# A change to a kernel

A Trainium2 kernel in raw Bass. Each change is traced through the code before it is run; then its result is given, and at the end why.

## The inputs

From the reference program:

~~~python
D_MODEL = 1024
BATCH = 1
SEQ = 256
DEPTH = 1
HEAD_DIM = 64
DSA_GROUPS = ((128, 1), (512, 4), (2048, 16))
DSA_HEADS_PER_GROUP = 4
DSA_HEADS = DSA_HEADS_PER_GROUP * len(DSA_GROUPS)
MOBA_HEADS = 8
MOBA_BLOCK = 256
MOBA_TOPK = 3
MOBA_Q_CHUNK = 64
D_FF = ((8 * D_MODEL // 3 + 127) // 128) * 128
DSA_WIDTH = DSA_HEADS * HEAD_DIM
MOBA_WIDTH = MOBA_HEADS * HEAD_DIM
DSA_OUT = DSA_HEADS_PER_GROUP * HEAD_DIM
IN_WIDTH = 3 * DSA_WIDTH + 3 * MOBA_WIDTH + 2 * D_MODEL
EPS = 1e-6
NEG = -1e30
f32 = jnp.float32
DEPTH_2 = 2
N_Q_A = 16
N_KV_A = 2
GROUP_A = N_Q_A // N_KV_A
WINDOW = 128
BLOCK = 128
N_H_B = 16
ROT_DIM = HEAD_DIM // 4
ROPE_THETA = 500000.0
D_FF_2 = -(-8 * D_MODEL // (3 * 256)) * 256
N_MIXERS = 2
N_A = (DEPTH_2 + 1) // 2
N_B = DEPTH_2 // 2
QKV_A = (N_Q_A + 2 * N_KV_A) * HEAD_DIM
QKV_B = 3 * N_H_B * HEAD_DIM
_drawn_inputs = setup_inputs
def setup_inputs(seed=0):
    out = dict(first_inputs(seed))
    for name, value in second_inputs(seed + 1).items():
        if name != "x":
            out[name + "_2"] = value
    return out
def setup_inputs(seed=0):
    import zlib
    import numpy as np
    out = dict(_drawn_inputs(seed))
    spreads = {}
    factors = {'norm_ffn1': 5.695,
     'norm_mix': 6.612,
     'norm_ffn2': 7.26,
     'norm_final': 2.768,
     'ada_b_2': 3.764,
     'norm1_g_2': 4.204,
     'q_norm_a_2': 8.0,
     'k_norm_a_2': 8.0,
     'sinks_a_2': 32.297,
     'norm2_g_2': 6.08}
    for name, (base, spread) in spreads.items():
        noise = np.random.default_rng([zlib.crc32(name.encode()), seed]).standard_normal(out[name].shape)
        drawn = base * np.exp(spread * noise) if base else spread * noise
        out[name] = __import__('jax').numpy.asarray(drawn.astype(out[name].dtype))
    for name, factor in factors.items():
        out[name] = (out[name] * factor).astype(out[name].dtype)
    return out
~~~

## The kernel

This version passes the check below. Parts that the changes do not touch are left out, as marked.

~~~python
from contextlib import ExitStack
import numpy as np
import concourse.bass as bass
from concourse import mybir
F32 = mybir.dt.float32
F32R = mybir.dt.float32r
I32 = mybir.dt.int32
ALU = mybir.AluOpType
ACT = mybir.ActivationFunctionType
AX = mybir.AxisListType
P = 128
T = 256
D = 1024
C = D // P
HD = 64
F = 2816
PAIRS = F // T
EPS = 1e-6
RING = 5
EXTRA = 2
AHEAD = 4
UNIT = 2048
HALF = D // 2
FFN_UNITS = 3 * PAIRS
SEG = 384
# ... lines 26 to 34 left out
BASE, TOTAL = {}, 0
for _name, _n in STAGES:
    BASE[_name] = TOTAL
    TOTAL += _n
def plan_slots():
# ... lines 40 to 43 left out
    last, loads = [-1] * (RING + EXTRA), [0] * (RING + EXTRA)
    slot, before, count = [], [], []
    for u in range(TOTAL):
        name, i = stage_of[u]
# ... lines 48 to 55 stand in the diff
        last[s] = u
        loads[s] += u > 0
# ... lines 58 to 65 stand in the diff
    H_BASE[_name] = _t
    _t += _n
X_STAGES = ["ffn0", "w_out", "ffn1", "wo_a", "ffn2", "wo_b", "ffn3"]
# ... lines 69 to 79 left out
SHIFT, SCALE, GATE = (0, 3), (1, 4), (2, 5)
# ... lines 81 to 86 left out
C_IDENT, C_ONES, C_TRI, C_INVF, C_EPS = 0, 128, 256, 384, 392
# ... lines 88 to 110 left out
def head_rows(h):
    return slice((h % 2) * HD, (h % 2) * HD + HD)
def attention_jobs_1():
# ... lines 114 to 118 left out
        jobs.append((True, segs, i // 2))
    for m in range(4):
        segs = [(18 + m, 22 + m, 26 + m, head_rows(h), head_rows(h), head_rows(h), 0, -8.0 * sb[h])
# ... lines 122 to 132 stand in the diff
SCORES, TURNED = 2, 5
PV = ((1,), (1, 0))
GQA_STEPS = 21
# ... lines 136 to 138 left out
def program(nc, inp, out):
    with ExitStack() as ctx:
        def sb(name, shape, dt=F32):
            return ctx.enter_context(nc.sbuf_tensor(name, shape, dt))
        def sem(name):
            return ctx.enter_context(nc.semaphore(name))
# ... lines 145 to 149 left out
        h_hi_t = sb("h_hi_t", [P, C, T], F32R)
        h_lo_t = sb("h_lo_t", [P, C, T], F32R)
# ... lines 152 to 169 left out
        arena = sb("arena", [P, 4 + 46 * T + 4 * 3 * SEG])
        def overlay(name, first, shape, dt=F32):
            return nc.alloc_sbuf_tensor_at(name, shape, dt, offset=at + 4 * first)
# ... lines 173 to 180 stand in the diff
        hid_lo = overlay("hid_lo", 10 * T, [P, 2, 2 * T], F32R)
        final_g = overlay("final_g", 14 * T, [P, D])
        raw_extra = [overlay(f"raw_extra{i}", (18 + 16 * i) * T, [P, UNIT]) for i in range(EXTRA)]
# ... lines 184 to 207 left out
        ps = ctx.enter_context(nc.psum_tensor("ps", [P, 8, 512], F32))
        vec_t, ada_bT = vecs[:, 0:64], vecs[:, 64:64 + 96]
        ident, ones = const[:, C_IDENT:C_IDENT + P], const[:, C_ONES:C_ONES + P]
        tri = const[:, C_TRI:C_TRI + P]
# ... lines 212 to 214 left out
        def tok(t):
            return slice(t * P, (t + 1) * P)
        def half(h):
# ... lines 218 to 222 left out
        hi_ready, lo_ready, unit_done = sem("hi_ready"), sem("lo_ready"), sem("unit_done")
        ada_used = sem("ada_used")
        ident_in, const_in, dist_in, mask2_in = sem("ident_in"), sem("const_in"), sem("dist_in"), sem("mask2_in")
        x_loaded, vec_loaded = [sem(f"x_loaded{i}") for i in range(2)], sem("vec_loaded")
        cond_in, sinks_in, pos_in, final_in = sem("cond_in"), sem("sinks_in"), sem("pos_in"), sem("final_in")
        gate_in = [sem(f"gate_in{i}") for i in range(2)]
        cond_ready, zero_set = sem("cond_ready"), sem("zero_set")
        x_new, x_mul, x_final = sem("x_new"), sem("x_mul"), sem("x_final")
        sq_ready, std_ready, rstd_ready, xn_ready = sem("sq_ready"), sem("std_ready"), sem("rstd_ready"), sem("xn_ready")
        tx_done, h_hi, h_lo, h_mod = sem("tx_done"), sem("h_hi"), sem("h_lo"), sem("h_mod")
        gu0_done, silu_done, hid_done = sem("gu0_done"), sem("silu_done"), sem("hid_done")
        hidT_done, hidhi_done, hidlo_done = sem("hidT_done"), sem("hidhi_done"), sem("hidlo_done")
# ... lines 235 to 241 stand in the diff
        A = [{n: sem(f"at_{n}") for n in ("scores", "moved", "max", "nmax", "exp", "rcp", "probs", "turned", "copied",
                                          "pv", "out")}]
        G = {n: sem(f"gq_{n}") for n in ("unit0", "square", "sum", "log", "root", "gained", "spun", "tok", "keyed", "scaled",
                                         "values", "turn", "turned", "scores", "front", "below", "sink", "exp", "flip",
                                         "copied", "pv", "den", "rec", "y", "yturn", "ones")}
        S = {n: sem(f"st_{n}") for n in ("z", "zm", "abs", "e", "ln", "sp", "c", "ex", "a", "pv", "out")}
        block = ctx.enter_context(nc.Block())
        def wait(eng, s, n):
            if n > 0:
                eng.wait_ge(s, n)
# ... lines 252 to 255 left out
        def h_count(n, t, c):
            order = ((0, 0), (1, 0), (0, 1), (1, 1)) if n == 0 else ((0, 0), (0, 1), (1, 0), (1, 1))
            return H_BASE[f"norm{n}"] + 4 * order.index((t, c // 4)) + c % 4 + 1
# ... lines 259 to 282 left out
        def _(sp):
            def load(u):
# ... lines 285 to 288 left out
                    return
                if u == BASE["ffn2"] + 1:
                    sp.wait_ge(G["turn"], 6)
# ... lines 292 to 299 stand in the diff
            sp.dma_start(vecs[:, :], inp["vecs"]).then_inc(vec_loaded, 16)
            load(0)
            sp.dma_start(x[:, 1, :], inp["x"].rearrange("(t p) d -> p t d", p=P)[:, 1, :]).then_inc(x_loaded[1], 16)
            for u in range(1, TOTAL):
                if u == BASE["ffn1"] + 8:
                    sp.wait_ge(h_lo, H_BASE["merged"])
                    sp.dma_start(final_g[:, :], inp["final_g"].partition_broadcast(P)).then_inc(final_in, 16)
                    sp.wait_ge(A[0]["moved"], 8)
                    sp.dma_start(const[:, C_DIST:C_DIST + 2 * SEG], inp["masks"]).then_inc(mask2_in, 16)
# ... lines 309 to 332 left out
        def _(act):
# ... lines 334 to 346 left out
            def hi(u):
                if u >= TOTAL:
                    return
                act.wait_ge(w_loaded[SLOT[u]], LOADS[u])
                act.activation(w_hi[SLOT[u]], raw[SLOT[u]], ACT.Copy).then_inc(hi_ready, 1)
            tables = []
            def load_table(function):
                tables.append(function)
                act.activation(table[:, len(tables):len(tables) + 1], table[:, 0:1], function)
# ... lines 356 to 367 left out
            def norm_hi(n, t, h):
                for c in range(4 * h, 4 * h + 4):
                    if n in UNSHIFTED:
                        act.wait_ge(tx_done, TX_BASE[n] + 2 * t + h + 1)
                        src = ps[:, 4 + 2 * t + h, (c % 4) * P:(c % 4 + 1) * P]
                        act.activation(h_hi_t[:, c, tok(t)], src, ACT.Copy, scale=vec_t[:, 8 * n + c:8 * n + c + 1]) \
                            .then_inc(h_hi, 1)
                    else:
                        act.wait_ge(h_mod, HM_BASE[n] + C * t + c + 1)
                        act.activation(h_hi_t[:, c, tok(t)], xn[:, t, c * P:(c + 1) * P], ACT.Copy).then_inc(h_hi, 1)
# ... lines 378 to 455 left out
            def rows_then(stage, n):
                u0 = BASE[stage]
# ... lines 458 to 471 left out
            def split_hi(name, src, n, s, count):
                act.wait_ge(s, count)
                for c in range(n):
                    act.activation(h_hi_t[:, y_tile(n, c), :], src(c), ACT.Copy).then_inc(h_hi, 1)
            def copy_out(stage, j, bank, tile, function=ACT.Copy):
                u = BASE[stage] + j
# ... lines 478 to 484 stand in the diff
                act.activation(qkv[:, tile:tile + 2, :].rearrange("p e (t n) -> p t e n", t=2),
                               ps[:, bank, :].rearrange("p (t e n) -> p t e n", t=2, e=2), ACT.Copy) \
                    .then_inc(proj_out, 1)
                hi(u + AHEAD)
            def attention(k, jobs):
                a = A[k]
                def exps(j):
                    joint, segs, _ = jobs[j]
# ... lines 493 to 495 left out
                    if joint:
                        act.activation(soft[:, b, 0:n, 0:P], soft[:, b, 0:n, 0:P], ACT.Exp, bias=stat[:, b, 4:5],
                                       scale=0.125, accum_out=stat[:, b, 8:9])
                        act.activation(soft[:, b, 0:n, P:SEG], soft[:, b, 0:n, P:SEG], ACT.Exp, bias=stat[:, b, 6:7],
                                       scale=0.125, accum_out=stat[:, b, 10:11]).then_inc(a["exp"], 1)
                        return
                    for s in range(n):
                        act.activation(soft[:, b, s, 0:P], soft[:, b, s, 0:P], ACT.Exp, bias=stat[:, b, 4 + s:5 + s],
                                       scale=0.125, accum_out=stat[:, b, 8 + s:9 + s])
                        i = act.activation(soft[:, b, s, P:SEG], soft[:, b, s, P:SEG], ACT.Exp,
                                           bias=stat[:, b, 6 + s:7 + s], scale=0.125,
# ... lines 507 to 514 left out
                def copy_y(j):
                    joint, segs, dst = jobs[j]
                    bank = PV[k][j % len(PV[k])]
                    act.wait_ge(a["pv"], j + 1)
                    for s in range(1 if joint else len(segs)):
                        src_rows, rows_ = segs[s][4], segs[s][5]
                        i = act.activation(qkv[rows_, dst, :], ps[src_rows, bank, s * T:(s + 1) * T], ACT.Copy)
                    i.then_inc(a["out"], 1)
                def step(t):
                    if 0 <= t - 2 < len(jobs):
                        copy_probs(t - 2)
                    if t < len(jobs):
                        exps(t)
                    if t >= 3:
                        copy_y(t - 3)
# ... lines 530 to 573 stand in the diff
                act.activation(sin_t[:, :, 0:8], rope[:, 3], ACT.Sin, scale=-1.0).then_inc(rope_a, 1)
                act.activation(cos_t[:, :, 8:16], rope[:, 4], ACT.Sin).then_inc(rope_a, 1)
                act.activation(cos_t[:, :, 0:8], rope[:, 4], ACT.Sin).then_inc(rope_a, 1)
            def gqa():
                u0, v0 = BASE["qkv_a"], BASE["wo_a"]
# ... lines 579 to 629 left out
                def y_hi(k):
                    t, o = k // 2, k % 2
                    act.wait_ge(G["yturn"], k + 1)
                    act.activation(h_hi_t[:, 4 * o:4 * o + 4, tok(t)], ps[:, 0, :].rearrange("p (m n) -> p m n", m=4),
                                   ACT.Copy).then_inc(h_hi, 1)
# ... lines 635 to 725 left out
            hi(3)
            act.wait_ge(cond_in, 16)
            act.activation(cond[:, :], cond[:, :], ACT.Silu).then_inc(cond_ready, 1)
# ... lines 729 to 736 stand in the diff
                    split_hi("y1", lambda c: qkv[:, c if c < 2 else 16 + c, :], 6, A[0]["out"], 8)
                if n < W_IN_VALUES:
                    copy_values("w_in", n, W_IN_BANKS[n], 2 * W_IN_ORDER[n])
# ... lines 740 to 743 left out
                if n == 18:
                    act.wait_ge(proj_out, 18)
                    act.activation(qkv[:, 30:36, :], qkv[:, 30:36, :], ACT.Sigmoid).then_inc(gates_ready, 1)
            for j in range(2):
                hi(BASE["w_up"] + j + AHEAD)
            for c in range(C):
                act.wait_ge(merge_m, c // 2 + 1)
                act.activation(h_hi_t[:, c, :], qkv[:, 30 + c, :], ACT.Copy).then_inc(h_hi, 1)
            hi(BASE["w_up"] + 2 + AHEAD)
            rows_then("w_out", 2)
# ... lines 754 to 763 stand in the diff
            V = nc.vector
            def lo(u):
                if u >= TOTAL:
                    return
                dve.wait_ge(hi_ready, u + 1)
                V.tensor_tensor(w_lo[SLOT[u]], raw[SLOT[u]], w_hi[SLOT[u]].bitcast(F32), ALU.subtract) \
                    .then_inc(lo_ready, 1)
# ... lines 771 to 841 left out
            def norm_mul(n, t, h):
                gain, shift = shifted[n]
                dve.wait_ge(tx_done, TX_BASE[n] + 2 * t + h + 1)
                for c in range(4 * h, 4 * h + 4):
                    V.tensor_scalar(xn[:, t, c * P:(c + 1) * P], turned_x(t, h, c), gain[:, c:c + 1], shift[:, c:c + 1],
                                    ALU.mult, ALU.add).then_inc(h_mod, 1)
            def norm_sub(n, t, h):
                for c in range(4 * h, 4 * h + 4):
                    dve.wait_ge(h_hi, h_count(n, t, c))
                    V.tensor_tensor(h_lo_t[:, c, tok(t)], xn[:, t, c * P:(c + 1) * P],
                                    h_hi_t[:, c, tok(t)].bitcast(F32), ALU.subtract).then_inc(h_lo, 1)
# ... lines 853 to 982 left out
            def split_lo(name, src, n, tiles=None):
                for c in range(n) if tiles is None else tiles:
                    dve.wait_ge(h_hi, H_BASE[name] + c + 1)
                    h = y_tile(n, c)
                    V.tensor_tensor(h_lo_t[:, h, :], src(c), h_hi_t[:, h, :].bitcast(F32), ALU.subtract) \
                        .then_inc(h_lo, 1)
# ... lines 989 to 1172 left out
                def y_lo(k):
                    t, o = k // 2, k % 2
                    dve.wait_ge(h_hi, H_BASE["y2"] + k + 1)
                    V.tensor_tensor(h_lo_t[:, 4 * o:4 * o + 4, tok(t)], ps[:, 0, :].rearrange("p (m n) -> p m n", m=4),
                                    h_hi_t[:, 4 * o:4 * o + 4, tok(t)].bitcast(F32), ALU.subtract).then_inc(h_lo, 1)
# ... lines 1178 to 1250 left out
            def stick():
                mask = dist(1)
                def masked(j):
# ... lines 1254 to 1286 stand in the diff
                if c < 3:
                    dve.wait_ge(first_hi, c + 1)
                else:
                    dve.wait_ge(hi_ready, 1)
                cols = slice(c * 512, (c + 1) * 512)
                V.tensor_tensor(w_lo[0][:, cols], raw[0][:, cols], w_hi[0][:, cols].bitcast(F32), ALU.subtract) \
                    .then_inc(first_lo if c < 3 else lo_ready, 1)
# ... lines 1294 to 1318 left out
            ffn(1, 2, 4, factor=0.5)
            dve.wait_ge(sinks_in, 48)
            V.tensor_scalar(sinks_neg[:, :], sinks[:, :], -1.0, None, ALU.mult)
# ... lines 1322 to 1331 stand in the diff
            TE = nc.tensor
            def three(dst, slot, cols, x_hi, x_lo, start, last):
                wh, wl = w_hi[slot][:, cols], w_lo[slot][:, cols]
                TE.matmul(dst, wh, x_hi, start=start, stop=False, skip_group_check=True)
                TE.matmul(dst, wh, x_lo, start=False, stop=False, skip_group_check=True)
                return TE.matmul(dst, wl, x_hi, start=False, stop=last, skip_group_check=True)
            def three_wide(dst, x_hi, x_lo, slot, cols, start, last):
                wh, wl = w_hi[slot][:, cols], w_lo[slot][:, cols]
# ... lines 1340 to 1354 stand in the diff
                    for n in range(C):
                        i = three(ps[:, bank + n // 2, (n % 2) * T:(n % 2 + 1) * T], SLOT[u],
                                  slice(k * D + n * P, k * D + n * P + P), x_hi(k), x_lo(k),
                                  first and k == 0 and n % 2 == 0, last and k == 1)
                i.then_inc(unit_done, 1)
            def turn_x(n, t):
# ... lines 1361 to 1372 left out
            def wide_rows(units, t, h, x_hi, x_lo, k_of, first, last):
                for j, u in enumerate(units):
                    for k in range(2):
                        i = three_wide(ps[:, 4 + 2 * t + h, :], x_hi(k_of[j] + k, t), x_lo(k_of[j] + k, t), SLOT[u],
# ... lines 1377 to 1398 stand in the diff
                    u = ffn_gate(f, p) + part
                    if t == 0 and u > 0:
                        pe.wait_ge(lo_ready, u + 1)
# ... lines 1402 to 1404 left out
                    for c in range(4 * part, 4 * part + 4):
                        if p == 0:
                            pe.wait_ge(h_lo, h_count(n, t, c))
# ... lines 1408 to 1504 left out
                down(p, 1, 1, True).then_inc(unit_done, 1)
            def rows_parts(stage, name, then):
                u0 = BASE[stage]
                h_of = lambda k, t: h_hi_t[:, k, tok(t)]
                l_of = lambda k, t: h_lo_t[:, k, tok(t)]
                def rows(t, j, h):
                    if h == 0:
                        pe.wait_ge(lo_ready, u0 + j + 1)
# ... lines 1513 to 1519 stand in the diff
                    elif t == 1 and h == 1:
                        i.then_inc(unit_done, 1)
                def second_half():
# ... lines 1523 to 1528 left out
            def rows_stage(stage, name, then):
                rows, second_half = rows_parts(stage, name, then)
                for j in range(4):
                    for h in range(2):
                        rows(0, j, h)
                second_half()
            def attention(k, jobs):
# ... lines 1536 to 1554 left out
                def pv(j):
                    joint, segs, _ = jobs[j]
                    pe.wait_ge(a["copied"], j + 1)
                    wait(pe, a["out"], j + 1 - len(PV[k]))
                    bank = PV[k][j % len(PV[k])]
                    for s, seg in enumerate(segs):
                        at_, v = 0 if joint else s * T, seg[2]
# ... lines 1562 to 1566 left out
                def step(t):
                    if t < len(jobs):
                        scores(t)
                    if 0 <= t - 3 < len(jobs):
                        pv(t - 3)
                    if 0 <= t - 2 < len(jobs):
                        turn(t - 2)
                return step
            def gqa():
# ... lines 1576 to 1590 stand in the diff
                    t, o = PREPS[e]
                    wait(pe, G["turned"], e)
                    if e == 5:
                        pe.wait_ge(h_lo, H_BASE["y2"] + 1)
# ... lines 1595 to 1741 left out
            def stick():
                def z(j):
                    pe.wait_ge(proj_out, 23 + PASS + 2 * (j // 2) + 2)
# ... lines 1745 to 1753 stand in the diff
                    pe.wait_ge(S["sp"], j + 1)
# ... lines 1755 to 1789 stand in the diff
                TE.matmul(ps[:, 0, 0:P], ident, ident, start=True, stop=True)
            turn_x(0, 1)
            ffn(0, 0, 1)
            pe.wait_ge(const_in, 16)
            value_pass("w_in", 1)
            step = attention(0, attention_jobs_1())
# ... lines 1796 to 1807 left out
            for j in range(3):
# ... lines 1809 to 1818 left out
                for b in range(4):
# ... lines 1820 to 1824 left out
                    i.then_inc(up_done if b < 3 else unit_done, 1)
            rows_stage("w_out", "merged", 2)
            ffn(1, 2, 4)
# ... lines 1828 to 1834 stand in the diff
    from concourse.bass_utils import run_bass_kernel_spmd as _run
    def arr(name, i=None):
        a = np.asarray(inputs[name])
# ... lines 1838 to 1841 left out
    def rows(name, i=0):
        w = arr(name, i)
        return w.reshape(w.shape[0] // T, 2, P, D).transpose(0, 2, 1, 3).reshape(-1, P, UNIT)
    def gate_up(gate, up, i):
        two = np.stack([arr(gate, i).reshape(2, 4, P, PAIRS, T), arr(up, i).reshape(2, 4, P, PAIRS, T)], 4)
        return two.transpose(3, 0, 2, 1, 4, 5).reshape(PAIRS, 2, P, UNIT)
    def ffn(gate, up, down, i):
        gu, d = gate_up(gate, up, i), rows(down, i)
        parts = [gu[0]]
# ... lines 1851 to 1861 stand in the diff
    vecs = np.concatenate([np.concatenate(gains).reshape(64, P), arr("ada_b_2").reshape(96, P)])
    arrays = {"x": arr("x", 0), "c": arr("c_2", 0), "positions": np.ascontiguousarray(arr("positions_2", 0).reshape(2, P).T),
              "ada_b": arr("ada_b_2"),
# ... lines 1865 to 1869 left out
    inp = {name: nc.dram_tensor(f"in_{name}", a.shape, mybir.dt.from_np(a.dtype), kind="ExternalInput").ap()
# ... lines 1871 to 1875 left out
~~~

## The check

Each version is built for the chip and then run in the instruction-level simulator with its race detector on. The run must end, and the outputs must be finite and agree with the reference within bounds. A version can fail by a data race, a semaphore race, a deadlock, NaN or inf, wrong values, a read of memory that it has not written, or a refusal by the build. The simulator fills memory that was never written with NaN and refuses most reads of bytes that still belong to an earlier tile.

## Change 1, to the kernel above

~~~diff
--- before.py
+++ after.py
@@ -48,8 +48,14 @@
         allowed = list(range(RING))
         if name.startswith("ffn") and (name == "ffn0" or i >= 1) and not 26 <= i <= 30:
             allowed += [RING, RING + 1]
-        if name in ("ffn1", "ffn2", "ffn3") and i in (1, 2):
+        elif name in ("ffn2", "qkv_b", "wo_b", "ffn3"):
+            allowed += [RING + 1]
+        if name == "ffn3" and i >= 1:
+            allowed = list(range(RING + EXTRA))
+        if name in ("ffn1", "ffn2") and i in (1, 2):
             allowed = [RING + i - 1]
+        if name == "ffn3" and i == 1:
+            allowed = [RING]
         s = min(allowed, key=lambda k: (last[k], k))
         slot.append(s)
         before.append(last[s])
@@ -58,8 +64,7 @@
         count.append(16 * loads[s])
     return slot, before, count
 SLOT, HELD, LOADS = plan_slots()
-EXTRA_FIRST = {u: name for name in ("ffn1", "ffn3")
-               for u in [min(u for u in range(BASE[name], BASE[name] + FFN_UNITS) if SLOT[u] >= RING)]}
+EXTRA_FIRST = min(u for u in range(BASE["ffn1"], TOTAL) if SLOT[u] >= RING)
 H_BASE, _t = {}, 0
 for _name, _n in [("norm0", 16), ("norm1", 16), ("y1", 6), ("merged", 8), ("norm2", 16), ("norm4", 16),
                   ("y2", 4), ("norm5", 16), ("norm6", 16), ("y3", 8), ("norm7", 16)]:
@@ -122,11 +127,9 @@
                 for h in (2 * m, 2 * m + 1)]
         jobs.append((False, segs, 18 + m))
     return jobs
-STICK_AFTER = [5, 6, 7, 8, 9, 10, 11]
-STREAM_BANKS = (0, 7)
 PASS = 4
 W_IN_BANKS = [0, 1, 2, 3, 0, 1, 2, 0, 1, 2, 1] + [0] * 11 + [2]
-W_IN_ORDER = [6, 7, 8, 13, 14, 0, 1, 2, 3, 4, 5, 9, 11, 10, 12] + list(range(15, 23))
+W_IN_ORDER = [6, 7, 13, 14, 8, 0, 1, 2, 3, 4, 5, 9, 11, 10, 12] + list(range(15, 23))
 W_IN_VALUES = 5
 QKV_B_ORDER = [8, 9, 10, 11, 0, 4, 1, 5, 2, 6, 3, 7]
 DSA_FIRST = 10
@@ -173,8 +176,8 @@
         qkv = overlay("qkv", 0, [P, 46, T])
         soft = overlay("soft", 46 * T, [P, 3, 3, SEG])
         probT = overlay("probT", 46 * T + 9 * SEG, [P, 3, SEG])
-        z_buf = overlay("z_buf", 46 * T, [P, 4, 2, SEG])
-        sp_buf = overlay("sp_buf", 46 * T + 8 * SEG, [P, 2, 2, SEG])
+        z_bufs = [overlay(f"z_buf{i}", (56 if i == 3 else 24 + 3 * i) * T, [P, 2, SEG]) for i in range(4)]
+        sp_buf = overlay("sp_buf", 50 * T, [P, 2, 2, SEG])
         hid = overlay("hid", 0, [P, 2, 2, T])
         silu_g = overlay("silu_g", 4 * T, [P, 2, T])
         hid_hi = overlay("hid_hi", 6 * T, [P, 2, 2 * T], F32R)
@@ -235,7 +238,7 @@
         acc_done = sem("acc_done")
         proj_out = sem("proj_out")
         mod_ps, mod_read, mod_bias, modg_done = sem("mod_ps"), sem("mod_read"), sem("mod_bias"), sem("modg_done")
-        up_done = sem("up_done")
+        up_done, value_done = sem("up_done"), sem("value_done")
         gates_ready, merge_a, merge_b, merge_m = sem("gates_ready"), sem("merge_a"), sem("merge_b"), sem("merge_m")
         rope_v, rope_s, rope_a = sem("rope_v"), sem("rope_s"), sem("rope_a")
         stored = sem("stored")
@@ -292,8 +295,10 @@
                     sp.wait_ge(G["sum"], 6)
                 elif u == BASE["ffn2"] + 2:
                     sp.wait_ge(G["pv"], 16)
-                elif u in EXTRA_FIRST:
-                    sp.wait_ge(h_lo, H_BASE[{"ffn1": "merged", "ffn3": "y3"}[EXTRA_FIRST[u]]] + 8)
+                elif u == EXTRA_FIRST:
+                    sp.wait_ge(h_lo, H_BASE["merged"] + 8)
+                elif u == BASE["ffn3"] + 1:
+                    sp.wait_ge(S["pv"], 8)
                 wait(sp, unit_done, HELD[u] + 1)
                 sp.dma_start(raw[SLOT[u]], inp["w"][u]).then_inc(w_loaded[SLOT[u]], 16)
             sp.dma_start(const[:, 0:P], inp["const"][:, 0:P]).then_inc(ident_in, 16)
@@ -478,7 +483,15 @@
                 act.wait_ge(unit_done, u + 1)
                 act.activation(qkv[:, tile:tile + 2, :], ps[:, bank, :].rearrange("p (c n) -> p c n", c=2),
                                function).then_inc(proj_out, 1)
-                hi(u + AHEAD)
+                if stage == "w_in":
+                    hi(u + AHEAD)
+            def copy_wide(stage, t, g, tile):
+                if t == 0:
+                    act.wait_ge(value_done, 2 * (stage == "qkv_b") + g + 1)
+                else:
+                    act.wait_ge(unit_done, BASE[stage] + 2 * g + 2)
+                act.activation(qkv[:, tile:tile + 4, tok(t)], ps[:, 2 * t + g, :].rearrange("p (e n) -> p e n", e=4),
+                               ACT.Copy).then_inc(proj_out, 1)
             def copy_values(stage, j, bank, tile):
                 u = BASE[stage] + j
                 act.wait_ge(unit_done, u + 1)
@@ -530,44 +543,116 @@
                 return step
             def stick():
                 act.preload_act_table_set("natural_log_exp_and_others")
-                def log_sum(j):
-                    act.wait_ge(S["zm"], j + 1)
-                    if j >= 2:
-                        act.wait_ge(S["c"], j - 1)
-                    act.activation(sp_buf[:, j % 2], z_buf[:, j % 4], ACT.Abs).then_inc(S["abs"], 1)
-                    act.wait_ge(S["abs"], j + 1)
-                    act.activation(sp_buf[:, j % 2], sp_buf[:, j % 2], ACT.Exp, scale=-1.0).then_inc(S["e"], 1)
-                    act.wait_ge(S["e"], j + 1)
-                    act.activation(sp_buf[:, j % 2], sp_buf[:, j % 2], ACT.Ln, bias=1.0).then_inc(S["ln"], 1)
+                def log_sum(j, part):
+                    z, sp_ = z_bufs[j % 4][:, :, :], sp_buf[:, j % 2]
+                    if part == 0:
+                        act.wait_ge(S["zm"], j + 1)
+                        wait(act, S["c"], j - 1)
+                        act.activation(sp_, z, ACT.Abs).then_inc(S["abs"], 1)
+                    elif part == 1:
+                        act.wait_ge(S["abs"], j + 1)
+                        act.activation(sp_, sp_, ACT.Exp, scale=-1.0).then_inc(S["e"], 1)
+                    else:
+                        act.wait_ge(S["e"], j + 1)
+                        act.activation(sp_, sp_, ACT.Ln, bias=1.0).then_inc(S["ln"], 1)
                 def weights(j):
                     act.wait_ge(S["ex"], j + 1)
-                    act.activation(z_buf[:, j % 4], z_buf[:, j % 4], ACT.Exp).then_inc(S["a"], 1)
+                    act.activation(z_bufs[j % 4][:, :, :], z_bufs[j % 4][:, :, :], ACT.Exp).then_inc(S["a"], 1)
                 def copy_y(j):
                     act.wait_ge(S["pv"], j + 1)
                     for s in range(2):
-                        i = act.activation(qkv[head_rows(s), j, :], ps[head_rows(s), 5, s * T:(s + 1) * T], ACT.Copy)
+                        i = act.activation(qkv[head_rows(s), j, :], ps[head_rows(s), 6, s * T:(s + 1) * T], ACT.Copy)
                     i.then_inc(S["out"], 1)
-                def step(t):
-                    if t < 8:
-                        log_sum(t)
-                    if 0 <= t - 3 < 8:
-                        copy_y(t - 3)
-                for n in range(PASS):
-                    copy_values("qkv_b", n, n, 16 + 2 * n)
-                for n in range(PASS, 12):
-                    t = STICK_AFTER.index(n) if n in STICK_AFTER else None
-                    if t is not None and t >= 2:
-                        weights(t - 2)
-                    copy_out("qkv_b", n, STREAM_BANKS[n % 2], 8 * (n % 2) + 2 * ((n - PASS) // 2))
-                    if t is not None:
-                        step(t)
-                for t in range(len(STICK_AFTER), 11):
-                    if t - 2 < 8:
-                        weights(t - 2)
-                    step(t)
-                    for c in (range(t - 2) if t == len(STICK_AFTER) else (t - 3,)):
-                        act.wait_ge(S["out"], c + 1)
-                        act.activation(h_hi_t[:, c, :], qkv[:, c, :], ACT.Copy).then_inc(h_hi, 1)
+                def y_hi(j):
+                    act.wait_ge(S["out"], j + 1)
+                    act.activation(h_hi_t[:, j, :], qkv[:, j, :], ACT.Copy).then_inc(h_hi, 1)
+                def copy_qk(n):
+                    copy_out("qkv_b", n, 4 + n % 2, 8 * (n % 2) + 2 * ((n - PASS) // 2))
+                u0, v0 = BASE["qkv_b"], BASE["wo_b"]
+                hi(u0 + 4)
+                hi(u0 + 5)
+                norm_hi(6, 1, 0)
+                norm_hi(6, 1, 1)
+                copy_wide("qkv_b", 0, 0, 16)
+                copy_wide("qkv_b", 0, 1, 20)
+                copy_wide("qkv_b", 1, 0, 16)
+                hi(u0 + 6)
+                hi(u0 + 7)
+                copy_wide("qkv_b", 1, 1, 20)
+                hi(u0 + 8)
+                hi(u0 + 9)
+                copy_qk(4)
+                hi(u0 + 10)
+                copy_qk(5)
+                hi(u0 + 11)
+                copy_qk(6)
+                hi(v0)
+                copy_qk(7)
+                log_sum(0, 0)
+                copy_qk(8)
+                log_sum(0, 1)
+                log_sum(1, 0)
+                log_sum(1, 1)
+                log_sum(0, 2)
+                log_sum(1, 2)
+                hi(v0 + 1)
+                copy_qk(9)
+                hi(v0 + 2)
+                log_sum(2, 0)
+                log_sum(2, 1)
+                hi(v0 + 3)
+                log_sum(2, 2)
+                weights(0)
+                log_sum(3, 0)
+                log_sum(3, 1)
+                copy_qk(10)
+                copy_y(0)
+                log_sum(3, 2)
+                weights(1)
+                log_sum(4, 0)
+                log_sum(4, 1)
+                log_sum(4, 2)
+                copy_y(1)
+                copy_qk(11)
+                y_hi(0)
+                weights(2)
+                hi(v0 + 4)
+                log_sum(5, 0)
+                log_sum(5, 1)
+                log_sum(5, 2)
+                weights(3)
+                y_hi(1)
+                copy_y(2)
+                y_hi(2)
+                log_sum(6, 0)
+                log_sum(6, 1)
+                log_sum(6, 2)
+                copy_y(3)
+                y_hi(3)
+                log_sum(7, 0)
+                log_sum(7, 1)
+                log_sum(7, 2)
+                weights(4)
+                weights(5)
+                copy_y(4)
+                weights(6)
+                y_hi(4)
+                copy_y(5)
+                y_hi(5)
+                weights(7)
+                copy_y(6)
+                load_table(ACT.Sqrt)
+                y_hi(6)
+                copy_y(7)
+                y_hi(7)
+                hi(v0 + 5)
+                hi(v0 + 6)
+                norm_root(7, 0)
+                norm_hi(7, 0, 0)
+                norm_hi(7, 0, 1)
+                hi(v0 + 7)
+                norm_root(7, 1)
+                load_table(ACT.Silu)
             def sincos():
                 act.wait_ge(rope_v, 7)
                 act.activation(sin_t[:, :, 8:16], rope[:, 3], ACT.Sin).then_inc(rope_a, 1)
@@ -729,8 +814,16 @@
             ffn(0, 0, 1)
             norm_hi(1, 1, 0)
             norm_hi(1, 1, 1)
+            copy_wide("w_in", 0, 0, 12)
+            hi(BASE["w_in"] + 4)
+            copy_wide("w_in", 0, 1, 26)
+            copy_wide("w_in", 1, 0, 12)
+            hi(BASE["w_in"] + 5)
+            hi(BASE["w_in"] + 6)
+            copy_wide("w_in", 1, 1, 26)
+            hi(BASE["w_in"] + 7)
             step = attention(0, attention_jobs_1())
-            for n in range(23):
+            for n in range(PASS, 23):
                 u = BASE["w_in"] + n
                 if n == 22:
                     act.wait_ge(unit_done, u + 1)
@@ -754,10 +847,7 @@
             ffn(1, 2, 4)
             gqa()
             ffn(2, 5, 6)
-            norm_hi(6, 1, 0)
-            norm_hi(6, 1, 1)
             stick()
-            rows_then("wo_b", 7)
             ffn(3, 7, None)
         @block.vector
         def _(dve):
@@ -1254,33 +1344,80 @@
                     dve.wait_ge(S["z"], j + 1)
                     wait(dve, S["pv"], j - 3)
                     for s in range(2):
-                        i = V.scalar_tensor_tensor(z_buf[:, j % 4, s, :], ps[:, 1 + s, 0:SEG], 0.125, mask,
+                        i = V.scalar_tensor_tensor(z_bufs[j % 4][:, s, :], ps[:, s, 0:SEG], 0.125, mask,
                                                    ALU.mult, ALU.add)
                     i.then_inc(S["zm"], 1)
                 def softplus(j):
                     dve.wait_ge(S["ln"], j + 1)
-                    V.scalar_tensor_tensor(sp_buf[:, j % 2], z_buf[:, j % 4], 0.0, sp_buf[:, j % 2],
+                    V.scalar_tensor_tensor(sp_buf[:, j % 2], z_bufs[j % 4][:, :, :], 0.0, sp_buf[:, j % 2],
                                            ALU.max, ALU.add).then_inc(S["sp"], 1)
                 def exponent(j):
                     dve.wait_ge(S["c"], j + 1)
-                    V.tensor_tensor(z_buf[:, j % 4], z_buf[:, j % 4], ps[:, 3:5, 0:SEG], ALU.subtract) \
-                        .then_inc(S["ex"], 1)
-                def step(t):
-                    if 0 <= t - 2 < 8:
-                        exponent(t - 2)
-                    if 0 <= t - 1 < 8:
-                        softplus(t - 1)
-                    if t < 8:
-                        masked(t)
-                for n in range(12):
-                    u = BASE["qkv_b"] + n
-                    if n in STICK_AFTER:
-                        step(STICK_AFTER.index(n))
-                    lo(u + AHEAD)
-                for t in range(len(STICK_AFTER), 11):
-                    step(t)
-                    split_lo("y3", lambda c: qkv[:, c, :], 8, range(5) if t == 8 else (t - 4,) if t > 8 else ())
-                split_lo("y3", lambda c: qkv[:, c, :], 8, (7,))
+                    z = z_bufs[j % 4][:, :, :]
+                    V.tensor_tensor(z, z, ps[:, 2:4, 0:SEG], ALU.subtract).then_inc(S["ex"], 1)
+                def y_lo(j):
+                    dve.wait_ge(h_hi, H_BASE["y3"] + j + 1)
+                    V.tensor_tensor(h_lo_t[:, j, :], qkv[:, j, :], h_hi_t[:, j, :].bitcast(F32), ALU.subtract) \
+                        .then_inc(h_lo, 1)
+                u0, v0 = BASE["qkv_b"], BASE["wo_b"]
+                norm_mul(6, 1, 0)
+                norm_mul(6, 1, 1)
+                norm_sub(6, 1, 0)
+                norm_sub(6, 1, 1)
+                for k in range(8):
+                    lo(u0 + 4 + k)
+                lo(v0)
+                masked(0)
+                masked(1)
+                masked(2)
+                softplus(0)
+                softplus(1)
+                lo(v0 + 1)
+                exponent(0)
+                masked(3)
+                lo(v0 + 2)
+                softplus(2)
+                exponent(1)
+                lo(v0 + 3)
+                softplus(3)
+                masked(4)
+                exponent(2)
+                softplus(4)
+                masked(5)
+                exponent(3)
+                y_lo(0)
+                lo(v0 + 4)
+                softplus(5)
+                masked(6)
+                exponent(4)
+                y_lo(1)
+                masked(7)
+                exponent(5)
+                softplus(6)
+                y_lo(2)
+                y_lo(3)
+                softplus(7)
+                exponent(6)
+                y_lo(4)
+                exponent(7)
+                y_lo(5)
+                y_lo(6)
+                y_lo(7)
+                dve.wait_ge(mod_read, 2 * (6 + GATE[0]) + 2)
+                dve.wait_ge(modg_done, 4)
+                add_to_x("wo_b", 0, 0, None, (0, 2))
+                add_to_x("wo_b", 0, 1, None, (0, 2))
+                lo(v0 + 5)
+                norm_rstd(7, 0)
+                lo(v0 + 6)
+                norm_mul(7, 0, 0)
+                norm_mul(7, 0, 1)
+                norm_sub(7, 0, 0)
+                norm_sub(7, 0, 1)
+                add_to_x("wo_b", 1, 0, None, (0, 2))
+                add_to_x("wo_b", 1, 1, None, (0, 2))
+                norm_rstd(7, 1)
+                lo(v0 + 7)
             dve.wait_ge(vec_loaded, 16)
             norm_lo(0, 0, 0)
             for c in range(4):
@@ -1322,10 +1459,7 @@
             dve.wait_ge(mask2_in, 16)
             gqa()
             ffn(2, 5, 6, gated=(1, 1))
-            norm_lo(6, 1, 0)
-            norm_lo(6, 1, 1)
             stick()
-            rows_then("wo_b", 7, gated=(0, 2))
             ffn(3, 7, None, gated=(1, 3))
         @block.tensor
         def _(pe):
@@ -1340,15 +1474,16 @@
                 TE.matmul(dst, x_hi, wh, start=start, stop=False, skip_group_check=True)
                 TE.matmul(dst, x_lo, wh, start=False, stop=False, skip_group_check=True)
                 return TE.matmul(dst, x_hi, wl, start=False, stop=last, skip_group_check=True)
-            def pair_unit(u, bank, h_base=None):
-                pe.wait_ge(lo_ready, u + 1)
-                for c in range(C):
-                    if h_base is not None:
-                        pe.wait_ge(h_lo, h_base + c + 1)
-                    for m in range(2):
-                        i = three(ps[:, bank, m * T:(m + 1) * T], SLOT[u], slice(c * T + m * P, c * T + m * P + P),
-                                  h_hi_t[:, c, :], h_lo_t[:, c, :], c == 0 and m == 0, c == C - 1)
-                i.then_inc(unit_done, 1)
+            def pair_unit(u, bank, parts=(0, 1)):
+                for part in parts:
+                    if part == 0:
+                        pe.wait_ge(lo_ready, u + 1)
+                    for c in range(4 * part, 4 * part + 4):
+                        for m in range(2):
+                            i = three(ps[:, bank, m * T:(m + 1) * T], SLOT[u], slice(c * T + m * P, c * T + m * P + P),
+                                      h_hi_t[:, c, :], h_lo_t[:, c, :], c == 0 and m == 0, c == C - 1)
+                    if part == 1:
+                        i.then_inc(unit_done, 1)
             def rows_unit(u, bank, x_hi, x_lo, first, last):
                 pe.wait_ge(lo_ready, u + 1)
                 for k in range(2):
@@ -1377,22 +1512,32 @@
                                        slice(k * D + h * HALF, k * D + (h + 1) * HALF), first and j == 0 and k == 0,
                                        last and j == len(units) - 1 and k == 1)
                 return i
-            def value_unit(u, t, bank, n=None):
+            def value_unit(u, t, bank):
                 if t == 0:
                     pe.wait_ge(lo_ready, u + 1)
                 for c in range(C):
-                    if n is not None:
-                        pe.wait_ge(h_lo, h_count(n, t, c))
                     i = three_wide(ps[:, bank, t * T:(t + 1) * T], h_hi_t[:, c, tok(t)], h_lo_t[:, c, tok(t)], SLOT[u],
                                    slice(c * T, (c + 1) * T), c == 0 and t == 0, c == C - 1)
                 if t == 1:
                     i.then_inc(unit_done, 1)
             def value_pass(stage, n):
                 for t in range(2):
-                    for j in range(PASS):
-                        if t == 0 and j == PASS // 2:
-                            turn_x(n, 1)
-                        value_unit(BASE[stage] + j, t, j, n if j == 0 else None)
+                    for g in range(2):
+                        for part in range(2):
+                            u = BASE[stage] + 2 * g + part
+                            if (t, g, part) == (0, 1, 0):
+                                turn_x(n, 1)
+                            if t == 0:
+                                pe.wait_ge(lo_ready, u + 1)
+                            for c in range(4 * part, 4 * part + 4):
+                                if g == 0:
+                                    pe.wait_ge(h_lo, h_count(n, t, c))
+                                i = three_wide(ps[:, 2 * t + g, :], h_hi_t[:, c, tok(t)], h_lo_t[:, c, tok(t)], SLOT[u],
+                                               slice((c % 4) * HALF, (c % 4 + 1) * HALF), c == 0, c == C - 1)
+                            if t == 1:
+                                i.then_inc(unit_done, 1)
+                            elif part == 1:
+                                i.then_inc(value_done, 1)
             def ffn(f, n, then):
                 u0 = BASE[f"ffn{f}"]
                 def gate_up(p, part, t):
@@ -1513,7 +1658,7 @@
                         if name == "y2":
                             pe.wait_ge(h_lo, H_BASE[name] + 2 * t + j // 2 + 1)
                         else:
-                            pe.wait_ge(h_lo, H_BASE[name] + (2 * j + 2 if name == "merged" else 8))
+                            pe.wait_ge(h_lo, H_BASE[name] + 2 * j + 2)
                     i = wide_rows([u0 + j], t, h, h_of, l_of, [2 * j], j == 0, j == 3)
                     if j == 3 and (t, h) != (1, 1):
                         i.then_inc(acc_done, 1)
@@ -1576,15 +1721,20 @@
                 u0 = BASE["qkv_a"]
                 wo, _ = rows_parts("wo_a", "y2", 5)
                 def unit(j, t, half):
-                    bank, at_ = (3 * t, 0) if j == 0 else (3 * t + 1 + (j - 1) // 2, (j - 1) % 2 * T)
                     u = u0 + j
                     if t == 0 and half == 0:
                         pe.wait_ge(lo_ready, u + 1)
-                    for c in range(4 * half, 4 * half + 4):
-                        if j == 0:
+                    if j == 0:
+                        for c in range(4 * half, 4 * half + 4):
                             pe.wait_ge(h_lo, h_count(4, t, c))
-                        i = three_wide(ps[:, bank, at_:at_ + T], h_hi_t[:, c, tok(t)], h_lo_t[:, c, tok(t)], SLOT[u],
-                                       slice(c * T, (c + 1) * T), c == 0 and at_ == 0, c == C - 1)
+                            i = three_wide(ps[:, 3 * t, 0:T], h_hi_t[:, c, tok(t)], h_lo_t[:, c, tok(t)], SLOT[u],
+                                           slice(c * T, (c + 1) * T), c == 0, c == C - 1)
+                    else:
+                        for k in (2 * half, 2 * half + 1):
+                            c = 4 * ((j - 1) % 2) + k
+                            i = three_wide(ps[:, 3 * t + 1 + (j - 1) // 2, :], h_hi_t[:, c, tok(t)],
+                                           h_lo_t[:, c, tok(t)], SLOT[u], slice(k * HALF, (k + 1) * HALF),
+                                           c == 0, c == C - 1)
                     if half == 1:
                         i.then_inc(unit_done if t == 1 else G["unit0"], 1)
                 def turn_qk(e):
@@ -1745,9 +1895,9 @@
                     wait(pe, S["zm"], j)
                     for s in range(2):
                         r = head_rows(s)
-                        TE.matmul(ps[:, 1 + s, 0:T], qkv[r, 8 + j, 0:P], qkv[r, j, :], start=True, stop=True,
+                        TE.matmul(ps[:, s, 0:T], qkv[r, 8 + j, 0:P], qkv[r, j, :], start=True, stop=True,
                                   skip_group_check=True)
-                        m = TE.matmul(ps[:, 1 + s, T:SEG], qkv[r, 8 + j, P:T], qkv[r, j, P:T], start=True, stop=True,
+                        m = TE.matmul(ps[:, s, T:SEG], qkv[r, 8 + j, P:T], qkv[r, j, P:T], start=True, stop=True,
                                       skip_group_check=True)
                     m.then_inc(S["z"], 1)
                 def c(j):
@@ -1755,35 +1905,75 @@
                     wait(pe, S["ex"], j)
                     for s in range(2):
                         sp0, sp1 = sp_buf[:, j % 2, s, 0:T], sp_buf[:, j % 2, s, T:SEG]
-                        TE.matmul(ps[:, 3 + s, 0:T], tri, sp0, start=True, stop=False, skip_group_check=True)
-                        TE.matmul(ps[:, 3 + s, P:T], ones, sp1, start=False, stop=True, skip_group_check=True)
-                        m = TE.matmul(ps[:, 3 + s, T:SEG], tri, sp1, start=False, stop=True, skip_group_check=True)
+                        TE.matmul(ps[:, 2 + s, 0:T], tri, sp0, start=True, stop=False, skip_group_check=True)
+                        TE.matmul(ps[:, 2 + s, P:T], ones, sp1, start=False, stop=True, skip_group_check=True)
+                        m = TE.matmul(ps[:, 2 + s, T:SEG], tri, sp1, start=False, stop=True, skip_group_check=True)
                     m.then_inc(S["c"], 1)
                 def pv(j):
                     pe.wait_ge(S["a"], j + 1)
                     wait(pe, S["out"], j)
                     for s in range(2):
-                        TE.matmul(ps[:, 5, s * T:(s + 1) * T], qkv[:, 16 + j, 0:P], z_buf[:, j % 4, s, 0:T],
+                        TE.matmul(ps[:, 6, s * T:(s + 1) * T], qkv[:, 16 + j, 0:P], z_bufs[j % 4][:, s, 0:T],
                                   start=(s == 0), stop=False, skip_group_check=True)
-                        m = TE.matmul(ps[:, 5, s * T + P:(s + 1) * T], qkv[:, 16 + j, P:T], z_buf[:, j % 4, s, T:SEG],
+                        m = TE.matmul(ps[:, 6, s * T + P:(s + 1) * T], qkv[:, 16 + j, P:T], z_bufs[j % 4][:, s, T:SEG],
                                       start=False, stop=True, skip_group_check=True)
                     m.then_inc(S["pv"], 1)
-                def step(t):
-                    if t < 8:
-                        z(t)
-                    if 0 <= t - 1 < 8:
-                        c(t - 1)
-                    if 0 <= t - 3 < 8:
-                        pv(t - 3)
+                wo, _ = rows_parts("wo_b", "y3", 7)
+                def unit(n, part=None):
+                    if part != 1 and n >= PASS + 2:
+                        pe.wait_ge(proj_out, 23 + n - 1)
+                    pair_unit(BASE["qkv_b"] + n, 4 + n % 2, (0, 1) if part is None else (part,))
                 value_pass("qkv_b", 6)
-                for n in range(PASS, 12):
-                    if n != PASS + 1:
-                        pe.wait_ge(proj_out, 23 + (1 if n == PASS else n - 1))
-                    pair_unit(BASE["qkv_b"] + n, STREAM_BANKS[n % 2])
-                    if n in STICK_AFTER:
-                        step(STICK_AFTER.index(n))
-                for t in range(len(STICK_AFTER), 11):
-                    step(t)
+                unit(4)
+                unit(5)
+                unit(6)
+                unit(7)
+                unit(8, 0)
+                z(0)
+                unit(8, 1)
+                z(1)
+                unit(9, 0)
+                z(2)
+                unit(9, 1)
+                c(0)
+                z(3)
+                unit(10, 0)
+                c(1)
+                unit(10, 1)
+                pv(0)
+                unit(11, 0)
+                z(4)
+                c(2)
+                pv(1)
+                unit(11, 1)
+                z(5)
+                c(3)
+                z(6)
+                c(4)
+                pv(2)
+                pv(3)
+                z(7)
+                c(5)
+                wo(0, 0, 0)
+                wo(0, 0, 1)
+                c(6)
+                pv(4)
+                c(7)
+                pv(5)
+                wo(0, 1, 0)
+                pv(6)
+                wo(0, 1, 1)
+                pv(7)
+                for j in (2, 3):
+                    for h in range(2):
+                        wo(0, j, h)
+                for j in range(2):
+                    for h in range(2):
+                        wo(1, j, h)
+                turn_x(7, 0)
+                for j in (2, 3):
+                    for h in range(2):
+                        wo(1, j, h)
             pe.wait_ge(ident_in, 16)
             turn_x(0, 0)
             for _ in range(10):
@@ -1828,7 +2018,6 @@
             gqa()
             ffn(2, 5, 6)
             stick()
-            rows_stage("wo_b", "y3", 7)
             ffn(3, 7, None)
 def kernel(**inputs):
     import concourse.bacc as _bacc
@@ -1851,11 +2040,18 @@
         for p in range(1, PAIRS):
             parts += [gu[p], d[p - 1:p]]
         return np.concatenate(parts + [d[PAIRS - 1:]])
+    def wide(units):
+        two = units.reshape(-1, 2, P, C, T).transpose(0, 2, 3, 1, 4).reshape(-1, P, 2, UNIT)
+        return two.transpose(0, 2, 1, 3).reshape(-1, P, UNIT)
     w_in, qkv_a, qkv_b = columns("w_in"), columns("wqkv_a_2"), columns("wqkv_b_2")
+    w_in, qkv_b = w_in[W_IN_ORDER], qkv_b[QKV_B_ORDER]
+    w_in = np.concatenate([wide(w_in[:PASS]), w_in[PASS:]])
+    qkv_b = np.concatenate([wide(qkv_b[:PASS]), qkv_b[PASS:]])
+    qkv_a = np.concatenate([qkv_a[4:], wide(qkv_a[:4])])
     w = np.concatenate([
-        ffn("ffn1_gate", "ffn1_up", "ffn1_down", 0), w_in[W_IN_ORDER], rows("w_up_a"), rows("w_up_b"), rows("w_out"),
-        ffn("ffn2_gate", "ffn2_up", "ffn2_down", 0), qkv_a[[4, 0, 1, 2, 3]], rows("wo_a_2"),
-        ffn("w_gate_2", "w_up_2", "w_down_2", 0), qkv_b[QKV_B_ORDER], rows("wo_b_2"),
+        ffn("ffn1_gate", "ffn1_up", "ffn1_down", 0), w_in, rows("w_up_a"), rows("w_up_b"), rows("w_out"),
+        ffn("ffn2_gate", "ffn2_up", "ffn2_down", 0), qkv_a, rows("wo_a_2"),
+        ffn("w_gate_2", "w_up_2", "w_down_2", 0), qkv_b, rows("wo_b_2"),
         ffn("w_gate_2", "w_up_2", "w_down_2", 1)])
     gains = [arr("norm_ffn1", 0), arr("norm_mix", 0), arr("norm_ffn2", 0), arr("norm_final"), arr("norm1_g_2", 0),
              arr("norm1_g_2", 1), arr("norm2_g_2", 0), arr("norm2_g_2", 1)]
~~~

### Trace

1. Hunks in order.
 - plan_slots: ring slots 0-4 plus extras 5 and 6. A new `elif` adds slot 6 for ffn2, qkv_b, wo_b and ffn3, and the i = 1, 2 rules change.
 - EXTRA_FIRST becomes one number.
 - W_IN_ORDER is permuted, and STICK_AFTER and STREAM_BANKS go.
 - z_buf becomes four z_bufs, and sp_buf moves to 50T.
 - value_done is added.
 - load: new wait S["pv"] >= 8 at ffn3+1.
 - ACT: copy_wide and a hand-ordered stick. DVE: the same stick, in PSUM banks 0-3.
 - PE: pair_unit in parts, wide value_pass, gqa unit, stick with wo_b inside; z in banks 0-1, c in 2-3, units in 4-5, pv in 6.
 - Host: `wide` repacks the weights.

2. Arena overlap in stick, with 2·SEG = 768 = 3T. z_bufs 0-2 take 24T-33T, z_bufs[3] 56T-59T, and sp_buf (4·SEG = 6T) 50T-56T. The arena has 46T + 18T + 4 elements. qkv tiles 0-23 end at 24T. raw_extra0 is 18T-26T and raw_extra1 is 34T-42T. Slot 6's raw buffer is clear of all of these. Slot 5 overlaps V tiles 18-23 and z_bufs[0], so its load needs every pv finished. `u == BASE["ffn3"] + 1` waits for S["pv"] >= 8, and i == 1 of ffn3 is forced to [RING]. That closes slot 5. Where the extra w_hi and w_lo lie is left out.

3. Wide repacking. Unit pair (2g, 2g+1) becomes [pair, P, C, 2, T], which is eight k-chunks of 512 columns, four per unit. value_pass reads `slice((c % 4) * HALF, ...)` from part c//4. Columns 0:256 belong to the first original unit and 256:512 to the second, so copy_wide's four 128-column tiles go to tile..tile+3. For w_in, the order 6, 7 gives tiles 12-15 and 13, 14 gives 26-29, matching copy_wide's 12 and 26. Unit n = 4 is 8, handled by copy_values at tile 16. For qkv_b, units 8-11 give tiles 16-23. The qkv_a wide pairs use chunk `4 * ((j - 1) % 2) + k`, as packed. Values agree.

4. Value copies: for t = 0, value_done counts g+1, then 2+g+1 for qkv_b. For t = 1, unit_done reaches BASE+2g+2. proj_out gains four per pass, so `23 + PASS` still fits.

5. PSUM in stick: unit n writes bank 4 + n%2. Units 4 and 5 come after turn_x(6, 1), whose transposes use banks 6-7. ACT reads banks 6-7 through norm_hi, and DVE through norm_mul. pv(0) writes bank 6 after S["a"], far behind those reads. z(0) writes bank 0 after waiting proj_out >= 23+4+2 = 29, beyond all four value copies. c(0) in bank 2 comes after S["sp"], later still. wo(0,0,0) writes bank 4 and wo(0,0,1) bank 5. They wait for h_lo of y3, and y_hi(0) follows copy_qk(11) on ACT. y_lo(0) therefore comes after the reads of both banks. wo(1, j, h) writes banks 6 and 7. It comes after pv(7), and its bank 6 needs copy_y(7). wo(0,3,h) waits for h_lo through y3+8, and y_hi(7) follows copy_y(7). That closes bank 6.

6. Stick for deadlock. ACT weights(0) needs exponent(0), which needs c(0), softplus(0) and log_sum(0,2). DVE runs masked(0..2) first, needing z(2). PE issues z(2) after unit(9,0), whose wait is proj_out >= 31 (copy_qk(4..7)). Those precede log_sum(0,0). masked(3) needs z(3), issued after c(0), which softplus(0) feeds. pv(0) comes before unit(11,0), which waits for proj_out 33 (copy_qk(9)), already issued. No cycle. masked(4) reuses z_bufs[0] after wait S["pv"] >= 1, and PE's pv(0) precedes z(4).

7. Slot plan for ffn2. Question: which slot does ffn2 unit 0 take? The first `if` needs `name == "ffn0" or i >= 1`, false at i = 0. The new `elif name in ("ffn2", ...)` is then true, so allowed = 0..4 plus 6. The choice is the smallest `last`. After ffn1 come five qkv_a and four wo_a units, all confined to slots 0-4, so each ring slot's last unit lies among those nine. Slot 6 was last used inside ffn1. ffn2 unit 0 therefore goes to slot 6 with certainty; formerly it went to a ring slot.

8. What guards that load? load(ffn2+0) matches no printed branch: ffn2+1 waits G["turn"] and G["sum"], ffn2+2 waits G["pv"] >= 16, and EXTRA_FIRST lies in ffn1. Only `wait(sp, unit_done, HELD[u] + 1)` remains, with HELD an ffn1 unit that finished long before. It follows wo_a unit 3's load, held by about qkv_a unit 3. The DMA into raw_extra1 (34T-42T) can thus start around the end of the qkv_a projection. Previously the first ffn2 write to slot 6 was unit 2, behind G["pv"] >= 16, the end of attention. That guard marks the slot 6 region as live in gqa until then. The gqa overlays are left out, so the exact bytes cannot be named, but nothing printed orders the DMA with them.

9. Second effect. ffn2 unit 2 is still forced to [RING + 1], so HELD[ffn2+2] = ffn2+0. Its load waits for unit 0 done on both token halves, needing norm_hi(5, 1). ACT performs hi four units ahead; in stick, `hi(v0 + 6)` and `hi(v0 + 7)` precede the second half's norm_hi. If gqa's left-out ACT order is alike, ACT waits for a weight that waits for ACT: a hang. It would come after the DMA of step 8.

10. The same test for ffn3. Unit 0 may take slot 6, whose raw buffer stick leaves free. Unit 1 is forced to 5, and unit 2 is free to take the oldest slot. This stage is sound on the printed lines.

11. Weighing. Stick, repacking and banks close. The certain change is ffn2 unit 0 landing in slot 6 ahead of the pv guard. The earliest consequence is an unordered DMA against gqa's buffers, with a hang at ffn2 unit 2 behind it. The forecast is a data race first; the left-out gqa layout is the doubt.

Verdict before the run: it fails with a data race (chance of passing: 22 in 100).

### Result

The version failed with a data race.

~~~text
RaceCondition: Single-core race (core 0)
WRITE(raw_extra1_64) without proper synchronization with prior op READ(soft_a_78) which is PE instruction #3341, but this WRITE is only synchronized with PE instructions through #3340. The current op is SDMA packets on HWDGE queue of SP (qSPDynamicHW) engines 0,1,2,3,4,5,6,7,8,9,10,11,12,13,14,15 (#113 on engine 0).
Prior Instruction I-8105 :  PE Matmult wait:S[gq_copied]>=1 out=[dt.float32@ps_set+512:[[4096, 128], [1, 128]]] in=[dt.float32@const_set:[[1932, 128], [1, 128]], dt.float32@soft_a_78_set+1024:[[2048, 128], [1, 128]]] start_tensor_calc=True stop_tensor_calc=True is_transpose=True tile_size=(128, 128) tile_position=(0, 0) 
Current Instruction I-306 :  SP DMACopy wait:S[unit_done]>=96 out=[dt.float32@raw_extra1_64_set:[[2048, 128], [1, 2048]]] in=[dt.float32@in_w_set+27525120:[[2048, 128], [1, 2048]]] queue=qSPDynamicHW mode=Copy oob_is_err=True cce_op=AluOpType.bypass single_packet=False ant_dge_precooked=True  update:S[w_loaded6]+=16
~~~

## Trying a fix

Steps 7 and 8 found it: `w_loaded6`, `raw_extra1_64` and weight offset 27525120 = 105 × 262144 name ffn2 unit 0 in slot 6; `unit_done` >= 96 leaves the PE read of `soft_a_78` unordered. The `elif` must exclude that unit; delaying it would keep step 9's dependency.

~~~diff
--- before.py
+++ after.py
@@ -49,5 +49,5 @@
         if name.startswith("ffn") and (name == "ffn0" or i >= 1) and not 26 <= i <= 30:
             allowed += [RING, RING + 1]
-        elif name in ("ffn2", "qkv_b", "wo_b", "ffn3"):
+        elif name in ("qkv_b", "wo_b", "ffn3") or (name == "ffn2" and i >= 1):
             allowed += [RING + 1]
         if name == "ffn3" and i >= 1:
~~~

Unit 0 of ffn2 returns to a ring slot, and unit 2, behind G["pv"] >= 16, is again the first load of slot 6 after ffn1. The ffn2 slots then rotate by seven; from qkv_b unit 5 to ffn3 unit 0 each load is held six units back, which matches the hand-written `hi` calls. The risk is the new stick, not yet reached by the run, and the left-out places of the extra split weights. Chance of passing: 77 in 100.

The patched version passed the check.

The run confirms that the patch cures the race; the version was not run on a chip. It gives up slot 6 for ffn2 unit 0 alone. "The ffn2 slots then rotate by seven" fails near the end: units 29 and 30 are held six back, unit 31 nine. "must exclude" is too strong: a delayed load was not tried, and step 9's hang rests on left-out ACT lines.

## Why change 1 failed

A slot that overlays live data whose last use is a compute instruction of another engine needs a wait or a barrier that places its load after that last use; the Trainium skill's DMA page states that the DMA engines do not wait on semaphores, so the wait belongs on the issuing sequencer before dispatch. Before the change, `i >= 1` kept ffn2 unit 0 out of slot 6, so `G["pv"]` >= 16 came first. On a chip the transpose could read weight bytes; that was not run.

The trace in hindsight. The forecast of a data race was right, and steps 7 and 8 decided it. The result settles step 8's doubt over the left-out overlays: `soft_a` lies under `raw_extra1`.

One sentence of step 5 is false, without effect on the verdict. For norm 6 only DVE reads banks 6-7, through `norm_mul(6, 1, h)`; `norm_hi(6, 1, h)` then waits for `h_mod`, which `norm_mul` raises, and reads `xn` in SBUF. The conclusion for pv(0) stands, since DVE runs both `norm_mul` calls before `masked(0)`.

Step 9 rested on a guess about ACT order in left-out lines ("If gqa's left-out ACT order is alike"). Its HELD claim follows from the code, but the run stopped before any such hang could show. The patched version lacks that link: ffn2 unit 2 is held by unit 95 again.

To carry over. When a slot planner's allowed set changes, recompute which unit first lands in each slot that overlays other data, and check that some wait still places that load after the last use of the data; a wait keyed to a fixed unit number does not move with the plan.
